# A change to a kernel

A Trainium2 kernel in raw Bass. Each change is traced through the code before it is run; then its result is given, and at the end why.

## The inputs

From the reference program:

~~~python
D_MODEL = 1024
BATCH = 1
SEQ = 512
DEPTH = 1
GRID_W = 64
CTX_LEN = 256
RMS_EPS = 1e-6
D_MIX = 2 * D_MODEL
HEAD_DIM = 64
SSD_WIDTH = D_MIX // 2
SSD_HEADS = SSD_WIDTH // HEAD_DIM
SSD_GROUPS = 4
SSD_HPG = SSD_HEADS // SSD_GROUPS
SSD_STATE = 128
SSD_CONV = 5
SSD_CHUNK = 128
SSD_CONV_DIM = SSD_WIDTH + 2 * SSD_GROUPS * SSD_STATE
HY_WIDTH = D_MIX - SSD_WIDTH
HY_HEADS = HY_WIDTH // HEAD_DIM
HY_ORDER = 2
HY_SHORT = 3
HY_EMB = 33
HY_BANDS = (HY_EMB - 1) // 2
HY_HIDDEN = 64
HY_TARGET = 1e-2
HY_FAST_DECAY = 0.3
HY_SLOW_DECAY = 1.5
HY_MAX_DECAY = math.log(HY_TARGET) / HY_FAST_DECAY
HY_MIN_DECAY = math.log(HY_TARGET) / HY_SLOW_DECAY
PEER_HEADS = 8
PEER_KEYS = 128
PEER_EXPERTS = PEER_KEYS * PEER_KEYS
PEER_TOPK = 16
PEER_DKEY = 256
PEER_BLOCK = 128
OFF_XBC = SSD_WIDTH
OFF_DT = OFF_XBC + SSD_CONV_DIM
OFF_HY = OFF_DT + 2 * SSD_HEADS
D_IN_PROJ = OFF_HY + (HY_ORDER + 1) * HY_WIDTH
DEPTH_2 = 2
N_EVEN = (DEPTH_2 + 1) // 2
N_ODD = DEPTH_2 // 2
def setup_inputs(seed=0):
    out = dict(first_inputs(seed))
    for name, value in second_inputs(seed + 1).items():
        if name != "x":
            out[name + "_2"] = value
    return out
def setup_inputs(seed=0):
    import zlib
    import numpy as np
    out = dict(_drawn_inputs(seed))
    spreads = {}
    factors = {'ssd_d': 2.803}
    for name, (base, spread) in spreads.items():
        noise = np.random.default_rng([zlib.crc32(name.encode()), seed]).standard_normal(out[name].shape)
        drawn = base * np.exp(spread * noise) if base else spread * noise
        out[name] = jnp.asarray(drawn.astype(out[name].dtype))
    for name, factor in factors.items():
        out[name] = (out[name] * factor).astype(out[name].dtype)
    return out
~~~

## The kernel

This version passes the check below. Parts that the changes do not touch are left out, as marked.

~~~python
import concourse.bass as bass
from concourse import mybir
from contextlib import ExitStack
import numpy as np
F32 = mybir.dt.float32
F32R = mybir.dt.float32r
U32 = mybir.dt.uint32
ALU = mybir.AluOpType
ACT = mybir.ActivationFunctionType
AX = mybir.AxisListType
class Queues:
    def __init__(self, nc, ctx):
        self.nc, self.ctx = nc, ctx
        self.q = {e: [] for e in ("tensor", "vector", "scalar", "gpsimd", "sync")}
        self.sems, self.count = {}, {}
        self.seen = {e: {} for e in self.q}
        self.pend = {e: {} for e in self.q}
        for e in ("tensor", "vector", "scalar", "gpsimd"):
            self.sem(e)
    def sem(self, name):
        if name not in self.sems:
            self.sems[name] = self.ctx.enter_context(self.nc.semaphore("s_" + name))
            self.count[name] = 0
        return self.sems[name]
    def _waits(self, eng, deps):
        want = dict(self.pend[eng])
        self.pend[eng] = {}
        stack = list(deps)
        while stack:
            d = stack.pop()
            if d is None:
                continue
            if not (isinstance(d, tuple) and d and isinstance(d[0], str)):
                stack.extend(d)
                continue
            want[d[0]] = max(want.get(d[0], 0), d[1])
        for s, v in want.items():
            if v > self.seen[eng].get(s, 0):
                self.seen[eng][s] = v
                self.q[eng].append(("w", self.sems[s], v))
    def op(self, eng, fn, deps, inc=True):
        self._waits(eng, deps)
        if not inc:
            self.q[eng].append(("o", fn, None, 0))
            return None
        self.count[eng] += 1
        self.q[eng].append(("o", fn, self.sems[eng], 1))
        return (eng, self.count[eng])
    def V(self, fn, *deps):
        return self.op("vector", fn, deps)
    def A(self, fn, *deps):
        return self.op("scalar", fn, deps)
    def G(self, fn, *deps):
        return self.op("gpsimd", fn, deps)
    def P(self, fn, *deps, inc=True):
        return self.op("tensor", fn, deps, inc)
    def D(self, out, in_, name, *deps, eng="sync"):
        self.sem(name)
        self._waits(eng, deps)
        self.count[name] += 16
        self.q[eng].append(("o", lambda e: e.dma_start(out, in_), self.sems[name], 16))
        return (name, self.count[name])
    def barrier(self, *engines):
        for e in engines or ("tensor", "vector", "scalar", "gpsimd"):
            for s in ("tensor", "vector", "scalar", "gpsimd"):
                if self.count[s]:
                    self.pend[e][s] = self.count[s]
    def emit(self):
        block = self.ctx.enter_context(self.nc.Block())
        def run(e, items):
            for it in items:
                if it[0] == "w":
                    e.wait_ge(it[1], it[2])
                elif it[2] is None:
                    it[1](e)
                else:
                    it[1](e).then_inc(it[2], it[3])
# ... lines 78 to 82 left out
RS, RW = 3, 3
RAW = ("w_mod",)
PRM_COLS = [
# ... lines 86 to 92 left out
CST_COLS = [("ident", 128), ("ones", 128), ("bd64", 128), ("triF", 128), ("triB", 128), ("mask2", 512),
            ("lev", 768), ("reset", 512), ("iota128", 128), ("iota16", 16), ("one1", 1)]
def layout(cols):
    at, out = 0, {}
    for name, n in cols:
        out[name] = (at, n)
        at += n
    return out, at
PRM, NPRM = layout(PRM_COLS)
CST, NCST = layout(CST_COLS)
# ... lines 103 to 119 left out
class Program:
    def __init__(self, nc, T, stages, dumps=None):
        self.nc, self.T, self.stages, self.dumps = nc, T, stages, dumps
        self.ctx = ExitStack()
    def al(self, n):
        at = self.top
        self.top += (n + 7) // 8 * 8
        assert self.top <= self.size, (self.top, self.size)
        return at
    def v(self, at, n):
        return self.A[:, at:at + n]
    def window(self, at, n):
        if (at, n) not in self.windows:
            self.windows[at, n] = self.nc.alloc_sbuf_tensor_at(f"R{at}_{n}", [128, n], F32R, offset=self.at0 + 4 * at)
        self.live = [w for w in self.live if w[0] + w[1] <= at or w[0] >= at + n] + [(at, n)]
        return self.windows[at, n][:, :]
    def vr(self, at, n):
        a, m = next(w for w in self.live if w[0] <= at and at + n <= w[0] + w[1])
        return self.windows[a, m][:, at - a:at - a + n]
    def prm(self, name, k=0, n=1):
        return self.v(self.prm0 + PRM[name][0] + k, n)
    def cst(self, name, k=0, n=None):
        at, m = CST[name]
        return self.v(self.cst0 + at + k, m if n is None else n)
    def bank(self):
        b = self.nb
        self.nb = (self.nb + 1) % 8
        assert not self.busy[b], "bank in use"
        self.busy[b] = True
        return b
    def done(self, b, *toks):
        self.busy[b] = False
        self.free[b] = list(toks)
    def load_unit(self, u):
        if u < len(self.units):
            name, i = self.units[u]
            s = u % RS
            self.loaded[u] = self.Q.D(self.v(self.st0 + 1024 * s, 1024), self.T[name][i], f"st{s}", self.st_free.get(u - RS))
    def split_units(self, upto):
        while self.next_split <= upto and self.next_split in self.loaded:
            u = self.next_split
            self.next_split += 1
            if self.units[u][0] in RAW:
                continue
            st, wr = self.st0 + 1024 * (u % RS), self.wr0 + 2048 * (u % RW)
            t = self.split(self.v(st, 1024), wr, wr + 1024, 1024, self.loaded[u], self.wr_free.get(u - RW), lo_eng=self.w_lo)
            self.splitted[u] = t
            self.st_free[u] = t
            self.load_unit(u + RS)
    def split(self, src, hi, lo, n, *deps, hi_eng="scalar", lo_eng="vector"):
        h, l = self.window(hi, n), self.window(lo, n)
        hv = h.bitcast(F32)
        t = self.act(h, src, ACT.Copy, deps) if hi_eng == "scalar" else self.cp(h, src, deps, eng=hi_eng)
        return self.tt(l, src, hv, ALU.subtract, t, eng=lo_eng)
    def released(self, u, tok):
        self.wr_free[u] = tok
        if self.units[u][0] in RAW:
            self.st_free[u] = tok
            self.load_unit(u + RS)
        self.split_units(u + RW)
    def mm(self, out, lhsT, rhs, start, stop, *deps, inc=None):
        return self.Q.P(lambda e: e.matmul(out, lhsT, rhs, start=start, stop=stop), *deps,
                        inc=stop if inc is None else inc)
    def group(self, outs, rhss, K, *deps):
        tok = None
        for k in range(K):
            u, j = divmod(self.cur, 8)
            self.cur += 1
            at = self.wr0 + 2048 * (u % RW) + 128 * j
            hi, lo = self.vr(at, 128), self.vr(at + 1024, 128)
            for i, (o, r) in enumerate(zip(outs, rhss)):
                xh, xl, *td = r(k)
                self.mm(o, hi, xh, k == 0, False, self.splitted[u], deps, td, inc=False)
                self.mm(o, hi, xl, False, False, inc=False)
                tok = self.mm(o, lo, xh, False, k == K - 1, inc=i == len(outs) - 1 and (k == K - 1 or j == 7))
            if j == 7:
                self.released(u, tok)
        return tok
    def pair(self, at, nt, w=512):
        return lambda k: (self.vr(at + w * k, w), self.vr(at + w * (nt + k), w))
    def tt(self, out, a, b, op, *deps, eng="vector"):
        return self.Q.op(eng, lambda e: e.tensor_tensor(out, a, b, op), deps)
    def ts(self, out, a, s1, op0, s2=None, op1=None, *deps, eng="vector"):
        if op1 is None:
            return self.Q.op(eng, lambda e: e.tensor_scalar(out, a, s1, None, op0), deps)
        return self.Q.op(eng, lambda e: e.tensor_scalar(out, a, s1, s2, op0, op1), deps)
    def stt(self, out, a, s, b, op0, op1, *deps, eng="vector"):
        return self.Q.op(eng, lambda e: e.scalar_tensor_tensor(out=out, in0=a, scalar=s, in1=b, op0=op0, op1=op1), deps)
    def cp(self, out, a, *deps, eng="vector"):
        return self.Q.op(eng, lambda e: e.tensor_copy(out, a), deps)
    def act(self, out, a, f, *deps, bias=0.0, scale=1.0):
        return self.Q.A(lambda e: e.activation(out, a, f, bias=bias, scale=scale), *deps)
    def rec(self, out, a, *deps):
        return self.Q.V(lambda e: e.reciprocal(out, a), *deps)
    def ms(self, out, value, *deps, eng="vector"):
        return self.Q.op(eng, lambda e: e.memset(out, value), deps)
    def tr(self, out, a, *deps, inc=True):
        return self.Q.P(lambda e: e.transpose(out, a, self.cst("ident")), *deps, inc=inc)
    def dump(self, name, ap, *deps):
        if self.dumps is not None:
            self.Q.barrier("gpsimd")
            o = self.nc.dram_tensor("dump_" + name, tuple(ap.shape), F32, kind="ExternalOutput").ap()
            t = self.Q.D(o, ap, "dump", deps, eng="gpsimd")
            for e in ("vector", "scalar", "tensor", "sync"):
                self.Q.pend[e]["dump"] = t[1]
            self.outtok = t
            self.dumps.append("dump_" + name)
    def begin(self):
        nc, ctx = self.nc, self.ctx
        self.Q = Queues(nc, ctx)
        self.size = 53100
        self.at0 = (nc.sbuf_base + 63) // 64 * 64
        self.A = nc.alloc_sbuf_tensor_at("A", [128, self.size], F32, offset=self.at0)
        self.windows, self.live = {}, []
        self.PS = [ctx.enter_context(nc.psum_tensor(f"ps{i}", [128, 512], F32)) for i in range(8)]
        self.top, self.nb, self.busy, self.free = 0, 0, [False] * 8, [[] for _ in range(8)]
# ... lines 236 to 239 left out
        self.units = [(n, i + j) for n, i, m in stream_order(self.stages) for j in range(m)]
        self.loaded, self.cur, self.next_split, self.w_lo = {}, 0, 0, "vector"
        self.st_free, self.wr_free, self.splitted = {}, {}, {}
        self.tp = self.Q.D(self.v(self.prm0, NPRM), self.T["prm"], "prm", eng="scalar")
        self.tc = self.Q.D(self.v(self.cst0, NCST), self.T["cst"], "cst", eng="scalar")
        for u in range(RS):
            self.load_unit(u)
        self.split_units(RW - 1)
        for e in ("vector", "scalar", "tensor", "gpsimd"):
            self.Q.pend[e].update({"prm": 16, "cst": 16})
        self.MOD = self.al(96)
        self.COL = self.al(64)
        self.HX = self.al(4096)
        self.base = self.top
        self.HR = self.base
        self.HODD = self.base + 17960
    def H(self, k):
        return self.v(self.HX + 512 * k, 512)
    def rstd(self, b, n, scale, eps, out, *deps):
        t = self.ts(out, self.PS[b][:, 0:n], scale, ALU.mult, eps, ALU.add, deps)
        self.done(b, t)
        t = self.act(out, out, ACT.Sqrt, t)
        return self.rec(out, out, t)
    def sumsq(self, srcs, n, sq, lhs, deps):
        b = self.bank()
        used = [None, None]
        for k, s in enumerate(srcs):
            q = self.v(sq + 512 * (k % 2), n)
            t = self.act(q, s, ACT.Square, used[k % 2], deps[k] if isinstance(deps, list) and len(deps) == len(srcs) else deps)
            used[k % 2] = self.mm(self.PS[b][:, 0:n], lhs, q, k == 0, k == len(srcs) - 1, t, self.free[b], inc=True)
        return b, used[(len(srcs) - 1) % 2]
    def norm(self, srcs, dsts, n, gains, shifts, eps, wk, deps, mean=False, parts=None):
        ones = self.cst("ones")
        nt = len(srcs)
        if mean:
            b = self.bank()
            for k in range(nt):
                t = self.mm(self.PS[b][:, 0:n], ones, srcs[k], k == 0, k == nt - 1, deps[k], self.free[b])
            nd = [self.stt(dsts[k], self.PS[b][:, 0:n], -1.0 / (128 * nt), srcs[k], ALU.mult, ALU.add, t) for k in range(nt)]
            self.done(b, nd[-1])
            srcs, deps = dsts, nd
        return self.norm_apply(srcs, dsts, n, gains, shifts, self.norm_r(srcs, n, eps, wk, deps), None, parts)
    def norm_r(self, srcs, n, eps, wk, deps):
        b, t = self.sumsq(srcs, n, wk, self.cst("ones"), deps)
        r = self.v(wk + 1024, n)
        return r, self.rstd(b, n, 1.0 / (128 * len(srcs)), eps, r, t)
    def norm_apply(self, srcs, dsts, n, gains, shifts, rt, deps, parts=None):
        out, nt = [], len(srcs)
        for k in range(nt):
            u = self.stt(dsts[k], srcs[k], gains[k], rt[0], ALU.mult, ALU.mult, rt[1], deps)
            if shifts is not None:
                u = self.act(dsts[k], dsts[k], ACT.Identity, u, bias=shifts[k])
            if parts is not None:
                u = [u, self.split(dsts[k], parts + n * k, parts + n * (nt + k), n, u,
                                   lo_eng="gpsimd" if k % 2 else "vector")]
            out.append(u)
        return out
# ... lines 297 to 336 left out
    def mod_cols(self, i, a, nm, *deps):
        return self.stt(self.v(self.COL + 8 * i, 8), self.v(self.MOD + a, 8), 1.0, self.prm(nm, 0, 8), ALU.add, ALU.mult, deps)
    def col(self, i, k):
        return self.v(self.COL + 8 * i + k, 1)
    def mod(self, m, k):
        return self.v(self.MOD + 8 * m + k, 1)
    def first(self):
        Q, PS, T = self.Q, self.PS, self.T
        CHX = self.al(4096)
        mark = self.top
        CHB, CHC = self.al(3072), self.al(2048)
        XTOK, BTOK, XDF, HS = self.al(6144), self.al(3072), self.al(4096), self.al(8192)
        XN = HS
        WKB = self.al(2048)
        WK = self.HX
        DT, AA, AC, DTE, ET, DW, S1, S2, S3 = (self.al(192) for _ in range(9))
        WDT = self.al(256)
        SCM, ROW = self.al(16), self.al(1024)
        self.row_free, self.row_tok = [None, None], {}
        XNC = WKB
# ... lines 357 to 359 left out
        tw = Q.D(self.v(WDT, 256), T["w_dt"], "wdt", eng="scalar")
# ... lines 361 to 369 left out
        tm = [t, self.mod_cols(0, 8, "norm1", t), self.mod_cols(1, 56, "norm1", t)]
# ... lines 371 to 378 left out
        xnd = self.nc.dram_tensor("normed", (128, 4096), F32, kind="Internal").ap()
# ... lines 380 to 383 left out
        def xnc(k):
            return self.vr(WKB + 256 * k, 256), self.vr(XDF + 2048 + 256 * k, 256)
        def xnt(k, tt):
            return self.v(CHX + 512 * k + 128 * tt, 128) if tt < 4 else self.v(BTOK + 256 * k + 128 * (tt - 4), 128)
        b = self.bank()
        for tt in range(6):
            for k in range(8):
                t = self.mm(PS[b][:, 32 * tt:32 * tt + 32], xnt(k, tt), self.v(WDT + 32 * k, 32), k == 0, k == 7, tw, self.free[b])
        d3 = self.v(DT, 192).rearrange("p (c h) -> p c h", c=6)
        def row6(ap):
            return ap.unsqueeze(1).to_broadcast([128, 6, 32])
        t = self.tt(d3, PS[b][:, 0:192].rearrange("p (c h) -> p c h", c=6), row6(self.prm("dt_bias", 0, 32)), ALU.add, t)
# ... lines 396 to 401 left out
        PB = WK
        AB = PB + 2 * 776
        z = [self.ms(self.v(PB + 776 * i + a, m), 0.0) for i in range(2) for a, m in ((0, 2), (514, 4), (774, 2))]
        wpb, wab, wxt = [z, z], [None, None], []
        XCT = XDF
# ... lines 407 to 457 left out
        def st(d, c):
            return HS + 4096 * d + 1024 * c
        hold = None
        XW = WK
# ... lines 462 to 492 left out
        def x16(at, w):
            return self.v(at, 1024).rearrange("p (h q) -> p h q", h=16)
# ... lines 495 to 502 left out
        EA, DM, CBM = WK, WK + 2048, WKB
        XD = (XDF, XTOK)
        TRI = ("triF", "triB")
# ... lines 506 to 572 left out
        XN = self.al(8192)
        self.xn = self.pair(XN, 8)
        XR = self.al(4096)
        tx = Q.D(self.v(XR, 4096), xnd, "xnr", txs, eng="scalar")
        tn = [self.split(self.v(XR + 512 * k, 512), XN + 512 * k, XN + 4096 + 512 * k, 512, tx) for k in range(8)]
        ZW, SQ, R = WK, WK + 1024, WK + 2048
# ... lines 579 to 603 left out
        dst, w, at = (XTOK, 1024, 128 * o) if o < 8 else (BTOK, 512, 128 * (o - 8))
# ... lines 605 to 619 left out
        tok = self.group([self.PS[b][:, :]], [self.xn], 8, self.free[b])
# ... lines 621 to 628 left out
    def sine(self, x, k, f, *deps):
        t = self.ts(x, x, f, ALU.mult, None, None, deps)
        t = self.ts(k, x, float(1 / (2 * np.pi)), ALU.mult, 12582912.0, ALU.add, t)
        t = self.ts(k, k, 12582912.0, ALU.subtract, None, None, t)
        for part in (6.28125, 0.0019350051879882812, 3.0199159819567e-07):
            t = self.stt(x, k, -part, x, ALU.mult, ALU.add, t)
        t = self.ts(x, x, 3.1415925, ALU.min, -3.1415925, ALU.max, t)
        return self.act(x, x, ACT.Sin, t)
    def hyena(self, OS, low):
        Q, PS, T = self.Q, self.PS, self.T
        VC, UT = self.al(4096), self.al(4096)
        WK, XP = self.al(1028), self.al(2048)
        TB, KW, M, H2 = self.al(8192), self.al(2048), self.al(1536), self.al(512)
        HF, YF = low, low + 4096
# ... lines 643 to 653 left out
        def filt(i):
            w, r = ((self.A[0:33, W12:W12 + 64], self.A[0:33, ZP:ZP + 512]), (self.A[0:64, W12 + 64:W12 + 128], h))[i]
            b = self.bank()
            t = self.mm(PS[b][0:64, :], w, r, True, True, th[0], self.free[b])
            t = self.ts(h, PS[b][0:64, :], P64("hy_b1" if i == 0 else "hy_b2"), ALU.add, None, None, t)
            self.done(b, t)
            th[0] = self.sine(h, kk, P64("sinf", i), t)
# ... lines 661 to 664 left out
        xd = self.nc.dram_tensor("factors", (16, 128, 512), F32, kind="Internal").ap()
# ... lines 666 to 687 left out
        tw = {}
        def load_f(order, half, *deps):
            for i, x in enumerate((a, bb)):
                at = 2048 * order + 1024 * i + 512 * half
                t = Q.D(x, T["hy_w3"][:, at:at + 512], "w3", deps, eng="scalar")
            tw[order, half] = [t, Q.D(self.v(DEC, 2048).rearrange("p (n c) -> p n c", n=4),
                                      T["decay"][order].rearrange("(n p) c -> p n c", p=128)[:, :, 512 * half:512 * half + 512], "dec", eng="scalar")]
# ... lines 695 to 717 left out
        def forward(order, half):
            nonlocal wh, wkw
            for f in range(2):
                def sums(src, w, deps):
                    bs = []
                    for i in range(2):
                        for par in range(2):
                            b = self.bank()
                            for nt in (2 * par, 2 * par + 1):
                                cs = TB + 4096 * order + 1024 * i + 256 * nt + 128 * f
                                tm = self.mm(PS[b][:, :], self.v(cs, 128), self.v(src[i] + w * nt, 512), nt % 2 == 0, nt % 2 == 1,
                                             deps, tdft[order], self.free[b])
                            bs.append((b, tm))
                    return bs
                K = []
# ... lines 733 to 781 left out
        wr, sq, to = None, None, []
        def norm_tiles(half):
            for o in range(4 * half, 4 * half + 4):
                vv = self.v(VC + 512 * o, 512)
                r = self.v(KW + 512 * (o % 2), 512)
                b = self.bank()
                qq = self.v(WK + 512 * (o % 2), 512)
                t = self.act(qq, vv, ACT.Square, tv[o], sq[o % 2])
                sq[o % 2] = t = self.mm(PS[b][:, :], self.cst("bd64"), qq, True, True, t, self.free[b])
                t = self.rstd(b, 512, 1.0 / 64, 1e-6, r, t, wr[o % 2])
                wr[o % 2] = tv[o] = self.stt(vv, vv, self.prm("hy_norm", o), r, ALU.mult, ALU.mult, t)
# ... lines 793 to 823 left out
        def rhs(k):
            return self.vr(parts[k][0], 512), self.vr(parts[k][1], 512), to[k]
# ... lines 826 to 850 left out
    NB, UT = 10, 10
    @classmethod
    def expert_order(cls):
        return [cls.NB] + list(range(cls.NB)) + list(range(cls.NB + 1, 16))
    def peer(self):
        Q, PS, T = self.Q, self.PS, self.T
        HN = self.HR
        self.top = HN + 8192
        dense = self.top
        ET, SP = self.al(1536), self.al(2048)
# ... lines 861 to 863 left out
        WK = SC0
# ... lines 865 to 880 left out
        NEG = -3.0e38
        acts = self.nc.dram_tensor("acts", (8 * self.NB, 128, 512), F32, kind="Internal").ap()
        spill, early = [], [0]
        def u_tiles(n):
            for _ in range(n):
                c = early[0]
                if c == 8 * self.NB:
                    return
                early[0] += 1
                b = self.bank()
                tok = self.group([PS[b][:, :]], [hn], 8, self.free[b])
                at = self.v(SP + 512 * (c % 4), 512)
                t = self.act(at, PS[b][:, :], ACT.Gelu, tok, spill[c - 4] if c >= 4 else None)
                self.done(b, t)
                spill.append(Q.D(acts[c], at, f"sp{c % 4}", t))
        self.w_lo = "gpsimd"
        def scores(tt):
            ss = []
            SC = SC0 + 2048 * (tt % 2)
# ... lines 900 to 910 left out
        for tt in range(4):
            ss, SC = ssn, SC0 + 2048 * (tt % 2)
            def top(n, w, src, alt, val, idx, deps):
                S = lambda a, i: self.v(a + w * i, w)
                v8 = lambda i, r: self.v(val + 16 * i + 8 * r, 8)
                x8 = lambda i, r: idx[:, 16 * i + 8 * r:16 * i + 8 * r + 8]
                t1 = [Q.V(lambda e, i=i: e.max(v8(i, 0), S(src, i)), deps) for i in range(n)]
                t2 = [Q.V(lambda e, i=i: e.match_replace(S(alt, i), v8(i, 0), S(src, i), NEG), t1[i]) for i in range(n)]
                t3 = [Q.V(lambda e, i=i: e.max_index(x8(i, 0), v8(i, 0), S(src, i)), t1[i]) for i in range(n)]
                t4 = [Q.V(lambda e, i=i: e.max(v8(i, 1), S(alt, i)), t2[i]) for i in range(n)]
                t5 = [Q.V(lambda e, i=i: e.max_index(x8(i, 1), v8(i, 1), S(alt, i)), t4[i]) for i in range(n)]
                return t5[-1]
# ... lines 923 to 962 left out
        STG, AB = self.al(16384), self.al(4096)
        gd = self.nc.dram_tensor("gates", (8, 128, 8192), F32, kind="Internal").ap()
# ... lines 965 to 987 left out
        OUT, TM, GB, AC = self.al(4096), self.al(1536), self.al(6144), self.al(16384)
# ... lines 989 to 994 left out
        def load_g(n):
            if n < 32:
                at = 2 * order[n // 2] + n % 2
                wg[n] = Q.D(self.v(GB + 2048 * (n % 3), 2048).rearrange("p (g x) -> p g x", g=8), gv[:, :, 256 * at:256 * at + 256],
                            f"gr{n % 3}", tgw, rg.get(n - 3))
        wtm, la = {}, {}
        def load_a(c):
            if c < 128 and order[c // 8] < self.NB:
                la[c] = Q.D(self.v(TM + 512 * (c % 3), 512), acts[8 * order[c // 8] + c % 8], f"la{c % 3}", wtm.get(c - 3), spill)
# ... lines 1004 to 1006 left out
        to = [None] * 8
# ... lines 1008 to 1048 left out
    ALPHA = 4.0 ** 0.25
    def ln(self, i, wk, deps, parts):
        return self.norm([self.H(k) for k in range(8)], [self.H(k) for k in range(8)], 512,
                         [self.prm("ln_g", 8 * i + k) for k in range(8)], [self.prm("ln_b", 8 * i + k) for k in range(8)],
                         1e-5 / self.ALPHA ** 2, wk, deps, mean=True, parts=parts)
    def split_tiles(self, src, at, nt, *deps):
        return [self.split(self.v(src + 512 * k, 512), at + 512 * k, at + 512 * (nt + k), 512, deps,
                           lo_eng="gpsimd" if k % 2 else "vector") for k in range(nt)]
    def add_back(self, src, K, factor, *deps):
        out = []
        for o in range(8):
            b = self.bank()
            tok = self.group([self.PS[b][:, :]], [src], K, deps, self.free[b])
            t = self.stt(self.H(o), self.PS[b][:, :], factor / self.ALPHA, self.H(o), ALU.mult, ALU.add, tok)
            self.done(b, t)
            out.append(t)
        return out
    def ffn(self, i, parts):
        PS = self.PS
        self.top = self.HR + 8192
        HB = self.al(22 * 1024)
        WK = self.al(1536)
        TM = self.al(1024)
        hr = self.pair(self.HR, 8)
# ... lines 1073 to 1093 left out
        tok = self.group([self.PS[b][:, :]], [self.pair(self.HR, 8)], 8, self.free[b])
# ... lines 1095 to 1102 left out
    def even(self):
        Q, PS, T = self.Q, self.PS, self.T
        hr = self.pair(self.HR, 8)
        self.top = self.HR + 8192
        YM = self.al(4096)
        WK, PW, SM = self.al(1536), self.al(1030), self.al(64)
        RGW, WIF = self.al(1024), self.al(64)
        tw = Q.D(self.v(RGW, 1024), T["rgw"], "rgw", eng="sync")
        tw2 = Q.D(self.v(WIF, 64), T["w_if"], "rgw", eng="sync")
        mark = self.top
        U, R, I_, GX = self.al(2048), self.al(2048), self.al(2048), self.al(2048)
# ... lines 1114 to 1137 left out
        TH = self.v(YM + 2048, 2048)
# ... lines 1139 to 1153 left out
        QK, VT, SO, G4, GBC, EM = self.al(4096), self.al(2048), self.al(2048), self.al(4096), self.al(1024), self.al(1024)
        DW = self.al(2048)
        BC = SM + 16
# ... lines 1157 to 1160 left out
        G = lambda i: self.A[0:4, G4 + 512 * i:G4 + 512 * i + 512]
# ... lines 1162 to 1186 left out
        VC = DW
# ... lines 1188 to 1206 left out
        for h in range(4):
# ... lines 1208 to 1217 left out
            for j in range(4):
                N = 512 - 128 * j
# ... lines 1220 to 1253 left out
    def head_norm(self, tiles, mat, n, eps, gain, shift, wk, r2, deps, after=None):
        wr = [after, after]
        for i, a in enumerate(tiles):
            y = self.v(a, 512)
            b = self.bank()
            t = self.mm(self.PS[b][:, :], self.cst(mat), y, True, True, deps[i], self.free[b])
            t = self.stt(y, self.PS[b][:, :], -1.0 / n, y, ALU.mult, ALU.add, t)
            self.done(b, t)
            b, t = self.sumsq([y], 512, wk, self.cst(mat), t)
            r = self.v(r2 + 512 * (i % 2), 512)
            t = self.rstd(b, 512, 1.0 / n, eps, r, t, wr[i % 2])
            t = self.stt(y, y, self.prm(gain, i), r, ALU.mult, ALU.mult, t)
            wr[i % 2] = t
            if shift is not None:
                t = self.ts(y, y, self.prm(shift, i), ALU.add, None, None, t)
        self.hn_tok = t
    def shifted(self, o, dst, wk, wst, mu):
        i = self.sc
        self.sc = (self.sc + 1) % 2
        b = self.bank()
        tok = self.group([self.PS[b][:, :]], [self.pair(self.HODD, 8)], 8, self.free[b])
        p = wk + 513 * i
        t = self.act(self.v(p + 1, 512), self.PS[b][:, :], ACT.Copy, tok, wst[i])
        self.done(b, t)
        t = self.tt(dst, self.v(p, 512), self.v(p + 1, 512), ALU.subtract, t)
        t = self.stt(dst, dst, mu, self.v(p + 1, 512), ALU.mult, ALU.add, t)
        wst[i] = t
        return t
    def tok4(self, src, dst, nt, o, deps, eng="vector"):
        b = self.bank()
        for c in range(4):
            t = self.tr(self.PS[b][:, 128 * c:128 * c + 128], self.v(src + 128 * c, 128), deps, self.free[b], inc=c == 3)
        d = self.v(dst, 512 * nt).rearrange("p (c x) -> p c x", c=4)[:, :, 128 * o:128 * o + 128]
        s = self.PS[b][:, :].rearrange("p (c x) -> p c x", c=4)
        t = self.cp(d, s, t) if eng == "vector" else self.act(d, s, ACT.Copy, t)
        self.done(b, t)
        return t
    def odd(self):
        Q, PS, T = self.Q, self.PS, self.T
        YM = self.al(4096)
        WK, PW, PC = self.al(1536), self.al(1026), self.al(32)
        LR, LW_ = self.al(512), self.al(512)
        tw = Q.D(self.v(LW_, 512), T["lora"], "lora", eng="sync")
        top0 = self.top
        R, K, KK = self.al(2048), self.al(2048), self.al(2048)
        AR, AT, BT, KT, VT = self.al(4096), self.al(2048), self.al(2048), self.al(2048), self.al(2048)
        mark = self.top
        V, LW, AV, CU = self.al(2048), self.al(2048), self.al(2048), self.al(2048)
        E1 = YM
        self.sc = 0
        z = [self.ms(self.v(PW + 513 * i, 1), 0.0) for i in range(2)]
        wst = [z, z]
        assert AT == self.HODD
        hxd = self.nc.dram_tensor("waiting", (128, 4096), F32, kind="Internal").ap()
        ths = Q.D(hxd, self.v(self.HX, 4096), "hxs", eng="gpsimd")
        t3 = []
        for o in range(12):
            d = (R, K, V)[o // 4] + 512 * (o % 4)
            t3.append(self.shifted(o, self.v(d, 512), PW, wst, self.prm("rk_mu", o)))
        t = self.shifted(12, self.v(LR, 512), PW, wst, self.prm("rk_mu", 12))
        rows = lambda a, b, at, n: self.A[a:b, at:at + n]
        t1 = self.act(rows(0, 32, LR, 512), rows(0, 32, LR, 512), ACT.Tanh, t)
        tl = self.act(rows(64, 128, LR, 512), rows(64, 128, LR, 512), ACT.Sigmoid, t)
        for c in range(4):
            b = self.bank()
            tm = self.mm(PS[b][:, :], rows(0, 32, LW_ + 128 * c, 128), rows(0, 32, LR, 512), True, True, t1, tl, tw, self.free[b])
            ta = self.act(self.v(LW + 512 * c, 512), PS[b][:, :], ACT.Sigmoid, tm, bias=self.prm("rk_w0", c))
            self.done(b, ta)
            b = self.bank()
            tm = self.mm(PS[b][:, :], rows(32, 64, LW_ + 128 * c, 128), rows(32, 64, LR, 512), True, True, self.free[b])
            ta = self.act(self.v(AV + 512 * c, 512), PS[b][:, :], ACT.Sigmoid, tm, bias=self.prm("rk_a0", c))
            self.done(b, ta)
        lw, av, cu, kk, r, k, v = (self.v(x, 2048) for x in (LW, AV, CU, KK, R, K, V))
        t = self.ts(lw, lw, float(-np.exp(-0.5)), ALU.mult, None, None, ta)
        for c in range(4):
            s = slice(512 * c, 512 * c + 512)
            tc = Q.V(lambda e, s=s: e.tensor_tensor_scan(cu[:, s], self.cst("reset"), lw[:, s], 0.0, ALU.mult, ALU.add), t)
        wr = [None, None]
        for c in range(4):
            d = self.v(KK + 512 * c, 512)
            t = self.ts(d, self.v(K + 512 * c, 512), self.prm("rk_kk", c), ALU.mult, None, None, t3[4 + c])
            b, t = self.sumsq([d], 512, WK, self.cst("bd64"), t)
            rr = self.v(WK + 1024, 512)
            t = self.act(rr, PS[b][:, :], ACT.Sqrt, t, wr[0])
            self.done(b, t)
            t = self.ts(rr, rr, 1e-12, ALU.max, None, None, t)
            t = self.rec(rr, rr, t)
            wr[0] = self.tt(d, d, rr, ALU.mult, t)
        for c in range(4):
            s = slice(512 * c, 512 * c + 512)
            e1 = self.v(E1, 2048)
            t = self.ts(e1[:, s], av[:, s], -1.0, ALU.add, self.prm("rk_ka", c), ALU.mult, ta)
            t = self.stt(k[:, s], e1[:, s], 1.0, k[:, s], ALU.add, ALU.mult, t, wr[0])
        E2 = YM + 2048
        ar = self.v(AR, 4096).rearrange("p (c t x) -> p (c t) x", c=4, t=4)
        f3 = lambda ap: ap.rearrange("p (u x) -> p u x", x=128)
        tE = self.act(self.v(E2, 2048), cu, ACT.Exp, tc)
        t5 = self.tt(ar[:, :, 128:256], f3(r), f3(self.v(E2, 2048)), ALU.mult, tE, t)
        tpc = self.cp(self.v(PC, 32), self.v(E2, 2048).rearrange("p (u x) -> p u x", x=64)[:, :, 63:64].rearrange("p u x -> p (u x)"), tE)
        t6 = self.tt(lw, cu, lw, ALU.subtract, tc)
        t6 = self.act(lw, lw, ACT.Exp, t6)
        t6 = self.stt(ar[:, :, 0:128], f3(kk), -1.0, f3(lw), ALU.mult, ALU.mult, t6)
        t7 = self.act(self.v(E2, 2048), cu, ACT.Exp, t5, tpc, scale=-1.0)
        t8 = self.tt(kk, kk, av, ALU.mult, t6, wr)
        t8 = self.tt(kk, kk, self.v(E2, 2048), ALU.mult, t8, t7)
        for c in range(4):
            s = slice(512 * c, 512 * c + 512)
            t9 = self.stt(r[:, s], r[:, s], self.prm("rk_rk", c), k[:, s], ALU.mult, ALU.mult, t5)
            b = self.bank()
            tm = self.mm(PS[b][:, :], self.cst("bd64"), r[:, s], True, True, t9, self.free[b])
            tb = self.tt(r[:, s], PS[b][:, :], v[:, s], ALU.mult, tm)
            self.done(b, tb)
        tk = self.tt(k, k, self.v(E2, 2048), ALU.mult, t9, t7)
        for c in range(4):
            self.tok4(V + 512 * c, VT, 4, c, t3)
            self.tok4(KK + 512 * c, BT, 4, c, t8, eng="scalar")
            self.tok4(K + 512 * c, KT, 4, c, tk)
            b = self.bank()
            for u in range(4):
                t = self.tr(PS[b][:, 128 * u:128 * u + 128], ar[:, 4 * c + u, 0:128], t6, self.free[b], inc=u == 3)
            t = self.act(self.v(AT, 2048).rearrange("p (c x) -> p c x", c=4)[:, :, 128 * c:128 * c + 128],
                         PS[b][:, :].rearrange("p (c x) -> p c x", c=4), ACT.Copy, t)
            self.done(b, t)
        Q.barrier()
        self.top = mark
        WT, HH = self.HX, self.HX + 2048
        for e in ("vector", "scalar"):
            Q.pend[e]["hxs"] = 16
        bufs = [self.al(4608) for _ in range(2)]
        wb = [None, None]
        def head(h, sl):
            buf = bufs[sl]
            MQ, NQ, XT, X, Z, L, AU = (buf + a for a in (0, 1024, 2048, 2560, 3072, 3584, 4096))
            c0, p0 = h // 2, 64 * (h % 2)
            p1 = p0 + 64
            ch = lambda at, tt, n=128: self.A[p0:p1, at + 512 * c0 + 128 * tt:at + 512 * c0 + 128 * tt + n]
            arh = lambda tt, a, n: self.A[p0:p1, AR + 1024 * c0 + 256 * tt + a:AR + 1024 * c0 + 256 * tt + a + n]
# ... lines 1391 to 1409 left out
            for tt in range(4):
                t = self.tr(PS[b][:, 128 * tt:128 * tt + 128], self.v(XT + 128 * tt, 128), txt, self.free[b], inc=tt == 3)
            tx = self.act(self.v(X, 512), PS[b][:, :], ACT.Copy, t)
            self.done(b, tx)
            tz = None
# ... lines 1415 to 1484 left out
        S = bufs[0]
# ... lines 1486 to 1499 left out
        for g in range(4):
            b = self.bank()
            for p0 in (0, 64):
                for c in range(1, 8):
                    at = AR + 1024 * g + 256 * (c // 2) + 128 + 64 * (c % 2)
                    tm = self.mm(PS[b][p0:p0 + 64, 64 * c:64 * c + 64], self.A[p0:p0 + 64, S + 256 * c + 64 * g:S + 256 * c + 64 * g + 64],
                                 self.A[p0:p0 + 64, at:at + 64], True, True, t, self.free[b])
            y = self.v(YM + 512 * g + 64, 448)
            ty.append(self.tt(y, y, PS[b][:, 64:512], ALU.add, tm))
            self.done(b, ty[-1])
        self.head_norm([YM + 512 * c for c in range(4)], "bd64", 64, 64e-5, "rk_lg", "rk_lb", WK, bufs[1], ty)
        t = self.tt(self.v(YM, 2048), self.v(YM, 2048), self.v(R, 2048), ALU.add, self.hn_tok)
        for c in range(4):
            b = self.bank()
            tm = self.mm(PS[b][:, :], rows(64, 128, LW_ + 128 * c, 128), rows(64, 128, LR, 512), True, True, self.free[b])
            y = self.v(YM + 512 * c, 512)
            t1 = self.tt(y, y, PS[b][:, :], ALU.mult, tm, t)
            self.done(b, t1)
        self.dump("yrk", self.v(YM, 2048))
        Q.barrier()
        self.top = top0
        for e in ("sync", "scalar"):
            Q.barrier(e)
        HR = self.al(8192)
        hr = self.pair(HR, 8)
        thx = Q.D(self.v(self.HX, 4096), hxd, "hxl", ths)
        tsp = self.split_tiles(self.HX, HR, 8, thx)
        GQ, GK, BC, VC, SO = self.al(1024), self.al(1024), self.al(1024), self.al(2048), self.al(2048)
        KE, VT, KT, AT, KV, S = self.al(1024), self.al(2048), self.al(1024), self.al(2048), self.al(2048), self.al(2048)
        E1, E2, GB, WG, GD, DC = self.al(1024), self.al(1024), self.al(256), self.al(128), self.al(512), self.al(16)
        tw = Q.D(self.A[0:16, GB:GB + 256], T["gla_gB"], "gla", eng="scalar")
        tw = Q.D(self.v(WG, 128), T["w_gd"], "gla", eng="scalar")
        proj = ((GQ, 2, ACT.Copy), (GK, 2, ACT.Copy), (VC, 4, ACT.Copy), (SO, 4, ACT.Silu))
        tp = {}
        for at, n, f in proj:
            tp[at] = []
            for o in range(n):
                b = self.bank()
                tok = self.group([PS[b][:, :]], [hr], 8, tsp, self.free[b])
                t = self.act(self.v(at + 512 * o, 512), PS[b][:, :], f, tok)
                self.done(b, t)
                tp[at].append(t)
        b = self.bank()
        for k in range(8):
            tm = self.mm(PS[b][0:16, :], self.v(WG + 16 * k, 16), self.H(k), k == 0, k == 7, tw, self.free[b])
        gd = self.A[0:16, GD:GD + 512]
        t = self.act(gd, PS[b][0:16, :], ACT.Copy, tm)
        self.done(b, t)
        for c in range(2):
            b = self.bank()
            tm = self.mm(PS[b][:, :], self.A[0:16, GB + 128 * c:GB + 128 * c + 128], gd, True, True, t, self.free[b])
            tx = self.ts(self.v(BC + 512 * c, 512), PS[b][:, :], self.prm("gla_gb", c), ALU.add, None, None, tm)
            self.done(b, tx)
        bc, e1, e2 = self.v(BC, 1024), self.v(E1, 1024), self.v(E2, 1024)
        t = self.act(e1, bc, ACT.Abs, tx)
        t = self.act(e1, e1, ACT.Exp, t, scale=-1.0)
        t = self.ts(e1, e1, 1.0, ALU.add, None, None, t)
        t = self.act(e1, e1, ACT.Ln, t)
        t = self.stt(bc, bc, 0.0, e1, ALU.min, ALU.subtract, t)
        t = self.ts(e1, bc, 1.0 / 16.0, ALU.mult, None, None, t)
# ... lines 1560 to 1563 left out
        t2 = self.act(e1, bc, ACT.Exp, t1)
        tdc = self.cp(self.v(DC, 16), k8(E1)[:, :, 63:64].rearrange("p u x -> p (u x)"), t2)
        tq = self.stt(self.v(GQ, 1024), self.v(GQ, 1024), 0.125, e1, ALU.mult, ALU.mult, t2, tp[GQ])
        t3 = self.act(e2, bc, ACT.Exp, t1, scale=-1.0)
        t4 = self.tt(k8(E1), k8(BC)[:, :, 63:64].to_broadcast([128, 16, 64]), k8(BC), ALU.subtract, tq, tdc)
        t4 = self.act(e1, e1, ACT.Exp, t4)
        te = self.tt(self.v(KE, 1024), self.v(GK, 1024), e1, ALU.mult, t4, tp[GK])
        tk = self.tt(self.v(GK, 1024), self.v(GK, 1024), e2, ALU.mult, t3, te)
        for c in range(4):
            tv = self.tok4(VC + 512 * c, VT, 4, c, tp[VC])
        for c in range(2):
            tke = self.tok4(KE + 512 * c, KT, 2, c, te)
        for h in range(4):
            g, p0 = h // 2, 64 * (h % 2)
            b = self.bank()
            for tt in range(4):
                s = slice(GK + 512 * g + 128 * tt, GK + 512 * g + 128 * tt + 128)
                sq = slice(GQ + 512 * g + 128 * tt, GQ + 512 * g + 128 * tt + 128)
                tm = self.mm(PS[b][:, 128 * tt:128 * tt + 128], self.A[p0:p0 + 64, s], self.A[p0:p0 + 64, sq], True, True, tq, tk, self.free[b])
# ... lines 1583 to 1585 left out
        for g in range(2):
# ... lines 1587 to 1595 left out
            for q in range(2):
                tkv = self.act(self.v(KV + 1024 * g, 1024).rearrange("p (c q x) -> p c q x", c=4, q=2)[:, :, q, :],
                               PS[bs[q]][:, :].rearrange("p (c x) -> p c x", c=4), ACT.Copy, tm)
                self.done(bs[q], tkv)
        sv = lambda g, c: self.v(S + 1024 * g + 128 * c, 128)
        kv = lambda g, c: self.v(KV + 1024 * g + 128 * c, 128)
        for g in range(2):
            t = self.cp(sv(g, 1), kv(g, 0), tkv)
            for c in range(1, 7):
                t = self.stt(sv(g, c + 1), sv(g, c), self.v(DC + 8 * g + c, 1), kv(g, c), ALU.mult, ALU.add, t, tdc)
        ty = []
        for h in range(4):
            g, p0 = h // 2, 64 * (h % 2)
            b = self.bank()
            for tt in range(4):
                self.mm(PS[b][:, 128 * tt:128 * tt + 128], self.v(VT + 512 * tt + 128 * h, 128), self.v(AT + 512 * h + 128 * tt, 128),
                        True, False, ta, self.free[b], inc=False)
                for c in (2 * tt, 2 * tt + 1):
                    if c == 0:
                        continue
                    tm = self.mm(PS[b][:, 64 * c:64 * c + 64], self.A[p0:p0 + 64, S + 1024 * g + 128 * c:S + 1024 * g + 128 * c + 128],
                                 self.A[p0:p0 + 64, GQ + 512 * g + 64 * c:GQ + 512 * g + 64 * c + 64], False, c % 2 == 1, t, inc=True)
            y = self.v(YM + 2048 + 512 * h, 512)
            ty.append(self.act(y, PS[b][:, :], ACT.Copy, tm))
            self.done(b, ty[-1])
        self.head_norm([YM + 2048 + 512 * h for h in range(4)], "ones", 128, 1e-5, "gla_norm", None, WK, E1, ty)
        t = self.tt(self.v(YM + 2048, 2048), self.v(YM + 2048, 2048), self.v(SO, 2048), ALU.mult, self.hn_tok)
        self.dump("ygla", self.v(YM + 2048, 2048))
        t = self.split_tiles(YM, HR, 8, t, ty)
        t = self.add_back(self.pair(HR, 8), 8, 1.0, t)
        self.ln(4, GQ, t, self.HR)
        Q.barrier()
        self.top = self.base
def build(nc, T, stages, dumps=None):
    p = Program(nc, T, stages, dumps)
    with p.ctx:
# ... lines 1632 to 1636 left out
        if "inj" in T:
            t = p.Q.D(p.v(p.HX, 4096).rearrange("p (k t) -> p k t", k=8), T["inj"].rearrange("(k p) t -> p k t", p=128), "inj")
            for e in ("vector", "scalar", "tensor", "gpsimd"):
                p.Q.pend[e].update({"inj": 16})
            p.split_tiles(p.HX, p.HR, 8, t)
            p.Q.barrier()
        if "even" in stages:
            p.ffn(0, p.HR)
            p.dump("a0", p.v(p.HX, 4096))
            p.even()
            p.dump("b0", p.v(p.HX, 4096))
            p.ffn(2, p.HR)
            p.dump("c0", p.v(p.HX, 4096))
        if "odd" in stages:
            p.ffn(3, p.HODD)
            p.dump("a1", p.v(p.HX, 4096))
            p.odd()
            p.dump("b1", p.v(p.HX, 4096))
# ... lines 1655 to 1657 left out
        t = p.Q.D(T["out"].rearrange("(k p) t -> p k t", p=128), p.v(p.HX, 4096).rearrange("p (k t) -> p k t", k=8), "out")
        p.Q._waits("sync", [t])
        p.Q.emit()
def blocks(w):
    K, N = w.shape
    a = w.reshape(K // 128, 128, N // 128, 128).transpose(2, 0, 1, 3)
    return units(a.reshape(-1, 128, 128))
def units(a):
    return np.ascontiguousarray(a.reshape(-1, 8, 128, 128).transpose(0, 2, 1, 3)).reshape(-1, 128, 1024)
def cols(x):
    x = np.asarray(x)
    return x.reshape(-1, 128).T
# ... lines 1670 to 1699 left out
def lay_out(I):
    I = {k: np.asarray(v) for k, v in I.items()}
# ... lines 1702 to 1704 left out
    P = {
# ... lines 1706 to 1759 left out
def kernel(**inputs):
    import concourse.bacc as _bacc
    from concourse.bass_utils import run_bass_kernel_spmd as _run
    arrays = lay_out(inputs)
    nc = _bacc.Bacc("TRN2", target_bir_lowering=False, num_devices=1)
    T = {n: nc.dram_tensor(f"in_{n}", a.shape, F32, kind="ExternalInput").ap() for n, a in arrays.items()}
    T["out"] = nc.dram_tensor("out_0_dram", (1024, 512), F32, kind="ExternalOutput").ap()
    build(nc, T, ("first", "peer", "even", "odd"))
    r = _run(nc, [{f"in_{n}": a for n, a in arrays.items()}], core_ids=[0])
    return np.ascontiguousarray(r.results[0]["out_0_dram"].T)[None]
~~~

## The check

Each version is built for the chip and then run in the instruction-level simulator with its race detector on. The run must end, and the outputs must be finite and agree with the reference within bounds. A version can fail by a data race, a semaphore race, a deadlock, NaN or inf, wrong values, a read of memory that it has not written, or a refusal by the build. The simulator fills memory that was never written with NaN and refuses most reads of bytes that still belong to an earlier tile.

## Change 1, to the kernel above

~~~diff
--- before.py
+++ after.py
@@ -252,7 +252,7 @@
         self.HX = self.al(4096)
         self.base = self.top
         self.HR = self.base
-        self.HODD = self.base + 17960
+        self.HODD = self.base + 18600
     def H(self, k):
         return self.v(self.HX + 512 * k, 512)
     def rstd(self, b, n, scale, eps, out, *deps):
@@ -1293,12 +1293,15 @@
         YM = self.al(4096)
         WK, PW, PC = self.al(1536), self.al(1026), self.al(32)
         LR, LW_ = self.al(512), self.al(512)
+        WG, GD = self.al(128), self.al(512)
+        twg = Q.D(self.v(WG, 128), T["w_gd"], "gla", eng="sync")
         tw = Q.D(self.v(LW_, 512), T["lora"], "lora", eng="sync")
         top0 = self.top
         R, K, KK = self.al(2048), self.al(2048), self.al(2048)
         AR, AT, BT, KT, VT = self.al(4096), self.al(2048), self.al(2048), self.al(2048), self.al(2048)
         mark = self.top
         V, LW, AV, CU = self.al(2048), self.al(2048), self.al(2048), self.al(2048)
+        SP = self.al(1024)
         E1 = YM
         self.sc = 0
         z = [self.ms(self.v(PW + 513 * i, 1), 0.0) for i in range(2)]
@@ -1312,6 +1315,25 @@
             t3.append(self.shifted(o, self.v(d, 512), PW, wst, self.prm("rk_mu", o)))
         t = self.shifted(12, self.v(LR, 512), PW, wst, self.prm("rk_mu", 12))
         rows = lambda a, b, at, n: self.A[a:b, at:at + n]
+        spd = self.nc.dram_tensor("linear", (12, 128, 512), F32, kind="Internal").ap()
+        spill = []
+        def later(n):
+            for _ in range(n):
+                c = len(spill)
+                if c == 12:
+                    return
+                b = self.bank()
+                tok = self.group([PS[b][:, :]], [self.pair(self.HODD, 8)], 8, self.free[b])
+                at = self.v(SP + 512 * (c % 2), 512)
+                t = self.act(at, PS[b][:, :], ACT.Silu if c >= 8 else ACT.Copy, tok, spill[c - 2] if c > 1 else None)
+                self.done(b, t)
+                spill.append(Q.D(spd[c], at, f"ls{c % 2}", t))
+        b = self.bank()
+        for k in range(8):
+            tm = self.mm(PS[b][0:16, :], self.v(WG + 16 * k, 16), self.H(k), k == 0, k == 7, twg, self.free[b])
+        gd = self.A[0:16, GD:GD + 512]
+        tgd = self.act(gd, PS[b][0:16, :], ACT.Copy, tm)
+        self.done(b, tgd)
         t1 = self.act(rows(0, 32, LR, 512), rows(0, 32, LR, 512), ACT.Tanh, t)
         tl = self.act(rows(64, 128, LR, 512), rows(64, 128, LR, 512), ACT.Sigmoid, t)
         for c in range(4):
@@ -1329,7 +1351,9 @@
             s = slice(512 * c, 512 * c + 512)
             tc = Q.V(lambda e, s=s: e.tensor_tensor_scan(cu[:, s], self.cst("reset"), lw[:, s], 0.0, ALU.mult, ALU.add), t)
         wr = [None, None]
+        later(1)
         for c in range(4):
+            later(1)
             d = self.v(KK + 512 * c, 512)
             t = self.ts(d, self.v(K + 512 * c, 512), self.prm("rk_kk", c), ALU.mult, None, None, t3[4 + c])
             b, t = self.sumsq([d], 512, WK, self.cst("bd64"), t)
@@ -1344,6 +1368,7 @@
             e1 = self.v(E1, 2048)
             t = self.ts(e1[:, s], av[:, s], -1.0, ALU.add, self.prm("rk_ka", c), ALU.mult, ta)
             t = self.stt(k[:, s], e1[:, s], 1.0, k[:, s], ALU.add, ALU.mult, t, wr[0])
+        later(2)
         E2 = YM + 2048
         ar = self.v(AR, 4096).rearrange("p (c t x) -> p (c t) x", c=4, t=4)
         f3 = lambda ap: ap.rearrange("p (u x) -> p u x", x=128)
@@ -1354,10 +1379,12 @@
         t6 = self.act(lw, lw, ACT.Exp, t6)
         t6 = self.stt(ar[:, :, 0:128], f3(kk), -1.0, f3(lw), ALU.mult, ALU.mult, t6)
         t7 = self.act(self.v(E2, 2048), cu, ACT.Exp, t5, tpc, scale=-1.0)
+        later(2)
         t8 = self.tt(kk, kk, av, ALU.mult, t6, wr)
         t8 = self.tt(kk, kk, self.v(E2, 2048), ALU.mult, t8, t7)
         for c in range(4):
             s = slice(512 * c, 512 * c + 512)
+            later(1)
             t9 = self.stt(r[:, s], r[:, s], self.prm("rk_rk", c), k[:, s], ALU.mult, ALU.mult, t5)
             b = self.bank()
             tm = self.mm(PS[b][:, :], self.cst("bd64"), r[:, s], True, True, t9, self.free[b])
@@ -1521,33 +1548,18 @@
         for e in ("sync", "scalar"):
             Q.barrier(e)
         HR = self.al(8192)
-        hr = self.pair(HR, 8)
-        thx = Q.D(self.v(self.HX, 4096), hxd, "hxl", ths)
-        tsp = self.split_tiles(self.HX, HR, 8, thx)
         GQ, GK, BC, VC, SO = self.al(1024), self.al(1024), self.al(1024), self.al(2048), self.al(2048)
         KE, VT, KT, AT, KV, S = self.al(1024), self.al(2048), self.al(1024), self.al(2048), self.al(2048), self.al(2048)
-        E1, E2, GB, WG, GD, DC = self.al(1024), self.al(1024), self.al(256), self.al(128), self.al(512), self.al(16)
-        tw = Q.D(self.A[0:16, GB:GB + 256], T["gla_gB"], "gla", eng="scalar")
-        tw = Q.D(self.v(WG, 128), T["w_gd"], "gla", eng="scalar")
-        proj = ((GQ, 2, ACT.Copy), (GK, 2, ACT.Copy), (VC, 4, ACT.Copy), (SO, 4, ACT.Silu))
-        tp = {}
-        for at, n, f in proj:
-            tp[at] = []
-            for o in range(n):
-                b = self.bank()
-                tok = self.group([PS[b][:, :]], [hr], 8, tsp, self.free[b])
-                t = self.act(self.v(at + 512 * o, 512), PS[b][:, :], f, tok)
-                self.done(b, t)
-                tp[at].append(t)
-        b = self.bank()
-        for k in range(8):
-            tm = self.mm(PS[b][0:16, :], self.v(WG + 16 * k, 16), self.H(k), k == 0, k == 7, tw, self.free[b])
-        gd = self.A[0:16, GD:GD + 512]
-        t = self.act(gd, PS[b][0:16, :], ACT.Copy, tm)
-        self.done(b, t)
+        E1, E2, GB, DC = self.al(1024), self.al(1024), self.al(256), self.al(16)
+        tw = Q.D(self.A[0:16, GB:GB + 256], T["gla_gB"], "glb", eng="scalar")
+        tp, o = {}, 0
+        for at, n in ((GQ, 2), (GK, 2), (VC, 4), (SO, 4)):
+            tp[at] = Q.D(self.v(at, 512 * n).rearrange("p (o t) -> p o t", o=n), spd[o:o + n].rearrange("o p t -> p o t"), f"ll{o}", spill)
+            o += n
+        thx = Q.D(self.v(self.HX, 4096), hxd, "hxl", ths)
         for c in range(2):
             b = self.bank()
-            tm = self.mm(PS[b][:, :], self.A[0:16, GB + 128 * c:GB + 128 * c + 128], gd, True, True, t, self.free[b])
+            tm = self.mm(PS[b][:, :], self.A[0:16, GB + 128 * c:GB + 128 * c + 128], gd, True, True, tw, tgd, self.free[b])
             tx = self.ts(self.v(BC + 512 * c, 512), PS[b][:, :], self.prm("gla_gb", c), ALU.add, None, None, tm)
             self.done(b, tx)
         bc, e1, e2 = self.v(BC, 1024), self.v(E1, 1024), self.v(E2, 1024)
@@ -1619,7 +1631,8 @@
             ty.append(self.act(y, PS[b][:, :], ACT.Copy, tm))
             self.done(b, ty[-1])
         self.head_norm([YM + 2048 + 512 * h for h in range(4)], "ones", 128, 1e-5, "gla_norm", None, WK, E1, ty)
-        t = self.tt(self.v(YM + 2048, 2048), self.v(YM + 2048, 2048), self.v(SO, 2048), ALU.mult, self.hn_tok)
+        t = self.tt(self.v(YM + 2048, 2048), self.v(YM + 2048, 2048), self.v(SO, 2048), ALU.mult, self.hn_tok, tp[SO])
+        Q._waits("vector", [thx])
         self.dump("ygla", self.v(YM + 2048, 2048))
         t = self.split_tiles(YM, HR, 8, t, ty)
         t = self.add_back(self.pair(HR, 8), 8, 1.0, t)
~~~

### Trace

1. The hunks, in order.
 - `HODD` moves from `base + 17960` to `base + 18600`.
 - `WG` (128) and `GD` (512) are placed before `top0`. `w_gd` is loaded on semaphore `gla` from sync.
 - `SP` (1024) is placed after `CU`.
 - `spd` (12 tiles), `spill` and `later` are defined: bank, group, `act` into `SP`, DMA on `ls0`/`ls1`. The `gd` matmuls move up.
 - `later` is called before and in the KK loop, before E2, before t8 and in the r loop.
 - The second half drops the HX resplit and the 12 groups. It loads GQ, GK, VC and SO from `spd` on `ll0`, `ll2`, `ll4`, `ll8`; `GB` uses `glb`, and `thx` comes later.
 - The final product gains `tp[SO]`, and vector waits on `thx`.

2. Does `assert AT == self.HODD` hold? From base: YM 4096, WK 5632, PW (1026 rounded to 1032) 6664, PC 6696, LR 7208, LW_ 7720, WG 7848, GD 8360 = `top0`. R, K, KK reach 14504 and AR reaches 18600. AT = base+18600, so it holds, provided odd starts at `base` as the old constant 17960 implies.

3. Does the space grow past the limit? AT to VT end at 26792 = `mark`. V, LW, AV, CU end at 34984 and SP at 36008. The two `bufs` of 4608 from `mark` also end at 36008. Second half: 8360 + 8192 + 7168 + 10240 + 2048 + 256 + 16 = 36280. Before: 7720 + 8192 + 7168 + 10240 + 2048 + 256 + 128 + 512 + 16 = 36280. The peak is unchanged, so no refusal for space.

4. Does ffn(3) clash with the new HODD? HB covers base+8192 to 30720 and HODD covers 18600 to 26792, so it stays inside HB, with WK above it. The parts are written by `ln` after sums over all eight H tiles, which follow the last add_back matmul of the printed helper. The middle of ffn is left out, but its scratch starts at 30720, so the shift changes nothing there.

5. Do the weight units still match? The stream was 13 shifted groups, 12 projections, 8 add_back. Now `later` runs 1+4+2+2 = 9 groups, then c=0,1,2 of the r loop give 12 and c=3 returns at once. No other group lies between, so the order is identical. Columns: c 0-1 GQ, 2-3 GK, 4-7 VC, 8-11 SO with Silu at `c >= 8`. The loads use o = 0, 2, 4, 8. These agree.

6. Are the HODD parts intact for all 12 groups? They share bytes with AT, BT, KT, VT. The first overwrite is `tok4(V + 512 * c, VT, ...)`, whose copy waits on a transpose queued after group 11. The Trainium skill's TensorE page states that MATMULs complete in program order, so that tensor count covers the group reads. BT, KT and AT copies wait on transposes too. Closed.

7. Is `gd` fed correctly? `w_gd` lands in WG with `twg`. H is still the ffn result, and `WT = self.HX` is written only after a barrier that covers tensor. GD lies below `top0`, so it survives both resets, and its readers wait on `tgd` and `tw`. `gla` and `glb` each carry one DMA. Sound.

8. Does removing the resplit lose a wait? `tsp` formerly implied that HX was loaded. Now the only later HX users are the stt of add_back on vector, after `Q._waits("vector", [thx])`, and what depends on them. `thx` itself is on sync behind `Q.barrier("sync")`. GQ, GK and VC consumers carry their `tp` tokens, and the loads wait on all of `spill` before reading `spd`. Closed.

9. Are the SP slots safe inside `later`? Slot c%2. At c=2 the act waits for `spill[0]` (ls0 = 16); at c=7 for `spill[5]` (ls1 = 48); at c=11 for `spill[9]` (ls1 = 80). Each semaphore has one DMA in flight. After the end, `spill[10]` (ls0 = 96) and `spill[11]` (ls1 = 96) are not yet waited on by any queue.

10. Who next writes SP's bytes? `self.top = mark` is followed by `bufs = [self.al(4608) for _ in range(2)]`. bufs[1] is mark+4608 to mark+9216. In `head`, L = buf+3584 is mark+8192 to 8704, exactly SP slot 0, and AU = buf+4096 is mark+8704 to 9216, exactly SP slot 1. Does something order those writes after DMAs 10 and 11?

11. `Q.barrier()` loops over `("tensor", "vector", "scalar", "gpsimd")` only. It proves that the `act` filling SP finished, and says nothing of the DMA that reads it. The sole DMA entry pended there is `Q.pend[e]["hxs"] = 16`, for the HX save. The first wait on ls0 = 96 or ls1 = 96 is on sync, in the `ll0` load, after all heads.

12. Could another DMA carry the order? Weight loads go out on the same sync queue, and compute waits on their `st` semaphores. By the Trainium skill's DMA page, completion is not FIFO per issuing engine, and only a DMA's full increment shows that it has landed. No `st` load queued behind DMAs 10 and 11 is waited on before the heads, so no `st` token orders those reads.

13. The lines of `head` that write L and AU are left out, but they are unchanged by the diff and cannot name the new `spill`. Both names are carved from every slot, and X of the same slot is seen written. The printed waits leave a DMA read of SP against an engine write of L or AU in slot 1 unordered.

14. Banks in `later`: each bank is released by `done` on its act, and the calls fall where none is held. Its F32R reads use the windows left live at HODD. No fault.

15. Weighing: layout, unit order, HODD reuse and reloads hold. The one fault is the write-after-read on SP by bufs[1], which no wait orders on any schedule, though much work lies between in time. A detector that follows ordering should report it during the heads, before any value could differ. The forecast is a data race; the remaining doubt is the unseen L and AU writers.

Verdict before the run: it fails with a data race (chance of passing: 14 in 100).

### Result

The version failed with a data race.

~~~text
RaceCondition: Single-core race (core 0)
WRITE(A_49) without proper synchronization with prior op READ(A_49) that updates s_ls0 to 96, but this WRITE only waited on s_ls0 >= 80. The prior op is SDMA packets on HWDGE queue of SP (qSPDynamicHW) engines 0,1,2,3,4,5,6,7,8,9,10,11,12,13,14,15 (#876 on engine 0).
Prior Instruction I-36873 :  SP DMACopy wait:S[s_scalar]>=1723 out=[dt.float32@linear_set+655360:[[512, 128], [1, 512]]] in=[dt.float32@A_49_set+51656:[[53100, 128], [1, 512]]] queue=qSPDynamicHW mode=Copy oob_is_err=True cce_op=AluOpType.bypass single_packet=False ant_dge_precooked=True  update:S[s_ls0]+=16
Current Instruction I-35007 :  PL TensorTensor wait:S[s_vector]>=3659 out=[dt.float32@A_49_set+51656:[[53100, 128], [1, 512]]] in=[dt.float32@A_49_set+48072:[[53100, 128], [256, 4], [1, 128]], dt.float32@A_49_set+11112:[[53100, 128], [0, 4], [1, 128]]] op=AluOpType.mult  update:S[s_gpsimd]++1
~~~

## Trying a fix

Steps 10 and 11 found it: `s_ls0` to 96 is `spill[10]`, reading SP slot 0 at 51656. The gpsimd TensorTensor writes there; its input at 48072 lies 3584 lower, so the output is L of `bufs[1]`. The write had waited only for 80. Slot 1 needs `ls1` at 96.

~~~diff
--- before.py
+++ after.py
@@ -1407,4 +1407,6 @@
         for e in ("vector", "scalar"):
             Q.pend[e]["hxs"] = 16
+        for e in ("vector", "scalar", "gpsimd"):
+            Q.pend[e].update({"ls0": 96, "ls1": 96})
         bufs = [self.al(4608) for _ in range(2)]
         wb = [None, None]
~~~

Twelve tiles make six DMAs on each semaphore, so 96 is the final count of both. Every engine that can write SBUF now waits for both before its first operation in the heads. The DMAs need only acts queued earlier, so no cycle arises. No space is added and no increment follows these waits. The remaining risk is a second race in the reloads, which the first one would have hidden; the printed dependencies there appear complete. Chance of passing: 88 in 100.

The patched version passed the check.

The run confirms that `ls0` and `ls1` at 96 on vector, scalar and gpsimd order the heads after the last spills; the patched version was not run on a chip. The patch cures the fault and keeps all of the change. It orders slightly more than the fault needs: heads in `bufs[0]` wait too, though SP lies only under `bufs[1]`. The `ls1` wait was not tested apart from the `ls0` wait.

## Why change 1 failed

The rule that decides the case comes from the message and the Trainium skill's DMA page: a DMA is known to have finished with its bytes at its full count, not when it is issued. In the passing kernel, `L` and `AU` of `bufs[1]` began just past `CU`, where no DMA read. On a chip nothing orders the read before the overwrite, so spilled tiles 10 and 11, the last two of the SO gate, could be corrupted, though much work lies between (not run).

The trace in hindsight. The forecast was right. Steps 10 and 11 decided it, and both hold: SP slot 0 is exactly `L` of `bufs[1]`, and the barrier leaves the DMA out.

Recounted: `top0` 8360, `mark` 26792, SP end 36008, second-half total 36280, nine groups before the r loop, waits 16, 48 and 80.

Step 13 rested on left-out lines for the writer of `L`; the result settles it as a Pool `TensorTensor`. The write to `AU` stays unnamed. Step 4 leaned on the unseen middle of `ffn`; the patched version's pass supports it in the simulator.

To carry over. When a change adds DMA spills from a staging buffer that a later `self.top = mark` hands to new buffers, check that every write to those bytes is ordered after the last spills that read them. A barrier that counts only compute engines does not cover them.
